# A change to a kernel

A Trainium2 kernel in raw Bass. Each change is traced through the code before it is run; then its result is given, and at the end why.

## The inputs

From the reference program:

~~~python
D_MODEL = 1024
BATCH = 1
SEQ = 512
DEPTH = 2
N_MIXERS = 2
N_POOL_GROUPS = 4
POOL_GROUP = D_MODEL // N_POOL_GROUPS
POOL_WINDOWS = (2, 4, 8, 16)
N_HEADS = 16
QK_NOPE = 64
QK_ROPE = 32
V_HEAD = 64
Q_LORA = D_MODEL // 4
KV_LORA = D_MODEL // 8
ROPE_THETA = 10000.0
D_FF = 11 * D_MODEL // 4
Q_BLOCK = 128
EPS = 1e-6
N_MOD = 9
N_POOL_LAYERS = (DEPTH + 1) // 2
N_MLA_LAYERS = DEPTH // 2
ATTN_SCALE = (QK_NOPE + QK_ROPE) ** -0.5
HEAD_DIM = 64
SB_HEADS = 8
SB_WIDTH = SB_HEADS * HEAD_DIM
NSA_HEADS = 8
NSA_KV_HEADS = 2
NSA_GROUP = NSA_HEADS // NSA_KV_HEADS
NSA_WIDTH = NSA_HEADS * HEAD_DIM
NSA_KV_WIDTH = NSA_KV_HEADS * HEAD_DIM
NSA_BRANCHES = 3
CMP_LEN = 32
CMP_STRIDE = 16
CMP_HIDDEN = 256
SEL_BLOCK = 64
SEL_TOP_N = 8
WINDOW = 512
NORM_EPS = 1e-6
FORCED_BONUS = 1e4
NEG_INF = -1e30
N_IN = 4 * SB_WIDTH + NSA_WIDTH + 6 * NSA_KV_WIDTH + NSA_BRANCHES * NSA_HEADS + NSA_WIDTH + 2 * D_MODEL
_drawn_inputs = setup_inputs
def setup_inputs(seed=0):
    out = dict(first_inputs(seed))
    for name, value in second_inputs(seed + 1).items():
        if name != "x":
            out[name + "_2"] = value
    return out
def setup_inputs(seed=0):
    import zlib
    import numpy as np
    out = dict(_drawn_inputs(seed))
    spreads = {}
    factors = {'pool_b': 3.956,
     'mla_q_norm': 6.183,
     'norm_g_2': 8.0,
     'q_norm_g_2': 8.0,
     'k_norm_g_2': 8.0,
     'cmp_pe_2': 8.0,
     'cmp_b1_2': 8.0}
    for name, (base, spread) in spreads.items():
        noise = np.random.default_rng([zlib.crc32(name.encode()), seed]).standard_normal(out[name].shape)
        drawn = base * np.exp(spread * noise) if base else spread * noise
        out[name] = __import__('jax').numpy.asarray(drawn.astype(out[name].dtype))
    for name, factor in factors.items():
        out[name] = (out[name] * factor).astype(out[name].dtype)
    return out
~~~

## The kernel

This version passes the check below. Parts that the changes do not touch are left out, as marked.

~~~python
from contextlib import ExitStack
import numpy as np
import concourse.bass as bass
from concourse import mybir
ALU = mybir.AluOpType
ACT = mybir.ActivationFunctionType
AXX = mybir.AxisListType.X
F32 = mybir.dt.float32
F32R = mybir.dt.float32r
I32 = mybir.dt.int32
P = 128
D = 1024
S = 512
NC = D // P
FF = 2816
NF = FF // P
UNIT = NC * P
RAW, RING, LEAD = 2, 4, 2
PAIRS = (NF - 2) // 2
# ... lines 20 to 41 left out
    def give(self, instruction, label):
        self.given += 1
        assert self.values[label] == self.given, (label, self.values[label], self.given)
        instruction.then_inc(self.sem, 1)
# ... lines 46 to 56 left out
        self.engine, self.sem, self.n = engine, sem, 0
# ... lines 58 to 81 left out
def kernel_program(nc, stream, ada, xT, params, consts, constsr, pool_band, mla_rope, rope_cst,
                   pos, w2, held, out, NU):
    col = param_columns()
    with ExitStack() as ctx:
# ... lines 86 to 107 left out
        par = at("par", [P, col.n])
        mod_base = top[0]
        mod = at("mod", [P, 18, NC])
        acol = at("acol", [P, NC])
        bcol = at("bcol", [P, NC])
        silu_c = at("silu_c", [P, NC])
# ... lines 114 to 139 left out
        ada_in_t = nc.alloc_sbuf_tensor_at("ada_in_t", [P, 8, D], F32, offset=region)
        ada_in_a = nc.alloc_sbuf_tensor_at("ada_in_a", [P, 4, D], F32, offset=a_base)
        ada_in_end = nc.alloc_sbuf_tensor_at("ada_in_end", [P, 2, D], F32, offset=a_base + 16 * 4 * S)
        ada_raw = at("ada_raw", [P, 2, D])
        silu_row = at("silu_row", [P, D])
        def first_block(c, which):
            n = 2 * c + which
            return (ada_in_t[:, n] if n < 8 else ada_in_a[:, n - 8] if n < 12 else
                    ada_in_end[:, n - 12] if n < 14 else ada_raw[:, n - 14])
# ... lines 149 to 175 left out
        z_hi = at("z_hi", [P, 4, D], F32R)
        z_lo = at("z_lo", [P, 4, D], F32R)
# ... lines 178 to 182 left out
        psum = ctx.enter_context(nc.psum_tensor("psum", [P, 8, S], F32))
# ... lines 184 to 188 left out
        c_loaded, small_loaded = sem("c_loaded"), sem("small_loaded")
# ... lines 190 to 192 left out
        shift_sums, columns_made, shift_by_dve = sem("shift_sums"), sem("columns_made"), sem("shift_by_dve")
        mod_biased = sem("mod_biased")
        row_spread, row_ready, mod_blocks = sem("row_spread"), sem("row_ready"), sem("mod_blocks")
# ... lines 196 to 219 left out
        value = Signal(sem("values"))
# ... lines 221 to 259 left out
        FFNS = ("ffn0", "ffn1", "ffn2", "ffn3")
# ... lines 261 to 289 left out
        def plan_ffn(L):
# ... lines 291 to 300 left out
            for q in range(2):
                value.plan((L, "silu", q))
# ... lines 303 to 315 left out
            for j in range(PAIRS):
# ... lines 317 to 324 left out
                value.plan((L, j, 1), (L, j, 2))
# ... lines 326 to 370 left out
        def split_hi(act, u):
# ... lines 372 to 377 left out
            act.activation(w_hi[:, u % RING], tile, ACT.Copy,
# ... lines 379 to 421 left out
        def dense_first(pe, L, u, g, units, lag=0):
# ... lines 423 to 454 left out
        def preload(act, function):
            if Preload.count:
                act.wait_ge(preloaded, Preload.count)
            act.activation(warm[:], eps[:, 0:1], function).then_inc(preloaded, 1)
            Preload.count += 1
        WIDE = 64
        def column_sums(pe, squares, b, place, first=False):
            for t in range(4):
                at_ = (4 * place + t) * WIDE
                mm = pe.matmul(psum[:, b, at_:at_ + WIDE], squares[:, t * P:(t + 1) * P], ones[:, 0:WIDE],
                               start=(first and t == 0), stop=True, skip_group_check=True)
            return mm
        def sum_columns(b, place):
            return psum[:, b, 4 * place * WIDE:4 * (place + 1) * WIDE:WIDE]
        def keep_busy(pe, b, count):
            for _ in range(count):
                pe.matmul(psum[:, b, 0:P], ident[:], ones[:], start=True, stop=True, skip_group_check=True)
        def spread_pe(pe, label, row, b):
            pe.wait_ge(inverses.sem, inverses.at(label))
            for t in range(4):
                mm = pe.matmul(psum[:, b, t * P:(t + 1) * P], stat[:, row, t:t + 1].broadcast_to((P, P)),
                               ident[:], start=(t == 0), stop=(t == 3), skip_group_check=True)
            spread.give(mm, label)
        def first_squares_act(act):
            for c in range(NC):
# ... lines 480 to 489 stand in the diff
            dve.wait_ge(sq_ready.sem, sq_ready.at(("ffn0", "pre", 0)))
            for c in range(1, NC):
                dve.wait_ge(sq_ready.sem, sq_ready.at(("ffn0", "pre", c)))
                op = dve.tensor_tensor(total, total, square_tiles[c], ALU.add)
                if c < NC - 1:
                    order.step(op)
                else:
                    x_squares.give(op, ("ffn0", "pre"))
        def full_root_act(act, L):
            act.wait_ge(sums.sem, sums.at((L, "pre", NC - 1)))
            roots.give(act.activation(stat[:, 3], sum_columns(4, 0), ACT.Sqrt, bias=eps[:, 0:1]), (L, "pre"))
        def full_pe(pe, L):
            pe.wait_ge(x_squares.sem, x_squares.at((L, "pre")))
            sums.give(column_sums(pe, square_tiles[0], 4, 0, first=True), (L, "pre", NC - 1))
        def gathered_pe(pe, L):
            for part, c in enumerate((NC - 2, NC - 1)):
                pe.wait_ge(x_squares.sem, x_squares.at((L, "pre", c)))
                sums.give(column_sums(pe, sq[:, part], 4, 0, first=(part == 0)), (L, "pre", c))
        def gather_dve(dve, order, L, c):
            def square(to):
                return dve.scalar_tensor_tensor(out=to, in0=X[:, c], scalar=1.0 / D, in1=X[:, c],
# ... lines 511 to 530 left out
        def pre_act(act, L, shift=None, between=None):
            for c in range(NC):
                act.wait_ge(scaled.sem, scaled.at((L, c)))
                if shift is None:
                    op = act.activation(h_hi[:, c], tb[:, c % 2], ACT.Copy)
                else:
                    op = act.activation(h_hi[:, c], tb[:, c % 2], ACT.Identity, bias=mod[:, shift, c:c + 1])
                part_hi.give(op, (L, c))
                if L in FFNS:
                    full.give(act.activation(h_full[:, c], tb[:, c % 2], ACT.Identity, bias=mod[:, shift, c:c + 1]),
# ... lines 541 to 550 left out
        def low_dve(dve, L, c, shift):
# ... lines 552 to 554 left out
            else:
                op = dve.scalar_tensor_tensor(out=h_lo[:, c], in0=tb[:, c % 2], scalar=mod[:, shift, c:c + 1],
                                              in1=h_hi[:, c].bitcast(F32), op0=ALU.add, op1=ALU.subtract)
            h_ready.give(op, (L, c))
        def column_dve(dve, own_order, to, gains, index, weight=1.0):
            dve.wait_ge(mod_biased, index - 1)
            own_order.step(dve.scalar_tensor_tensor(out=to[:], in0=mod[:, index], scalar=1.0, in1=gains,
# ... lines 562 to 564 left out
        def pre_dve(dve, L, columns, shift=None):
# ... lines 566 to 571 left out
        def post_chunk_act(act, L, n, g, y, scale=1.0 / 32, bias=0.0):
# ... lines 573 to 593 left out
        def post_chunk_dve(dve, own_order, L, n, g, y):
# ... lines 595 to 600 left out
            if L == "pool":
                b = col.at["pool_b"] + n
                op = dve.tensor_scalar(y(n), bank(g + n), par[:, b:b + 1], pool_col[:, 0, n:n + 1],
# ... lines 604 to 610 left out
            product = dve.scalar_tensor_tensor(out=rstd[:] if n == 0 else tb[:, 1], in0=X[:, n], scalar=2.0 / D,
# ... lines 612 to 685 left out
                own_order.link(dve.tensor_tensor(ta[:, c % 2], y(c), psum[:, 6], ALU.mult))
                moved[c] = own_order.n
            move(0)
            for c in range(NC):
                dve.wait_ge(own_order.sem, moved[c])
                x_ready.give(dve.tensor_tensor(X[:, c], X[:, c], ta[:, c % 2], ALU.add), (L, c))
                if c == 0:
                    dve.wait_ge(spread.sem, spread.at((F, "s")))
                else:
                    low_dve(dve, after, c - 1, shift)
                dve.wait_ge(x_ready.sem, x_ready.at((L, c)))
                scale_dve(dve, after, c, columns)
                if c + 1 < NC:
                    if c >= 1:
                        dve.wait_ge(x_ready.sem, x_ready.at((L, c - 1)))
                    move(c + 1)
            low_dve(dve, after, NC - 1, shift)
        def row_pe(pe):
            pe.wait_ge(value.sem, value.at("silu_c"))
            for k in range(NC):
                mm = pe.matmul(psum[:, k // 4, k % 4 * P:k % 4 * P + P], silu_c[:, k:k + 1].broadcast_to((P, P)),
                               ident[:], start=(k % 4 == 0), stop=(k % 4 == 3), skip_group_check=True)
            mm.then_inc(row_spread, 1)
        def shift_pe(pe, c):
            pe.wait_ge(first_loaded[c][0], 16)
            for k in range(NC):
                mm = pe.matmul(psum[:, 6, c:c + 1], first_block(c, 0)[:, k * P:k * P + P], silu_c[:, k:k + 1],
                               start=(k == 0), stop=(k == NC - 1), skip_group_check=True)
            mm.then_inc(shift_sums, 1)
        def columns_act(act, c):
            g = col.at["norm_g"] + c
            act.wait_ge(mod_blocks, c + 1)
            act.activation(acol[:, c:c + 1], mod[:, 1, c:c + 1], ACT.Identity, scale=par[:, g:g + 1],
                           bias=par[:, g:g + 1]).then_inc(columns_made, 1)
            made = c + 1 + sum(e < c for e in SHIFT_BY_PE)
            if c in SHIFT_BY_PE:
                b = col.at["ada_b"] + c
                act.wait_ge(shift_sums, SHIFT_BY_PE.index(c) + 1)
                act.activation(mod[:, 0, c:c + 1], psum[:, 6, c:c + 1], ACT.Identity,
                               bias=par[:, b:b + 1]).then_inc(columns_made, 1)
                made += 1
            else:
                act.wait_ge(shift_by_dve, c - sum(e < c for e in SHIFT_BY_PE) + 1)
            act.wait_ge(columns_made, made)
        def first_chunk_act(act, c):
            act.wait_ge(scaled.sem, scaled.at(("ffn0", c)))
            part_hi.give(act.activation(h_hi[:, c], h_full[:, c], ACT.Identity, scale=acol[:, c:c + 1],
                                        bias=mod[:, 0, c:c + 1]), ("ffn0", c))
            full.give(act.activation(h_full[:, c], h_full[:, c], ACT.Identity, scale=acol[:, c:c + 1],
                                     bias=mod[:, 0, c:c + 1]), ("ffn0", c))
        def dot_dve(dve, row, j, n):
# ... lines 737 to 745 stand in the diff
        def first_scale_dve(dve, c):
            scaled.give(dve.tensor_tensor(h_full[:, c], X[:, c], psum[:, 5], ALU.mult), ("ffn0", c))
        def first_low_dve(dve, c):
            dve.wait_ge(part_hi.sem, part_hi.at(("ffn0", c)))
            dve.wait_ge(full.sem, full.at(("ffn0", c)))
            h_ready.give(dve.tensor_tensor(h_lo[:, c], h_full[:, c], h_hi[:, c].bitcast(F32), ALU.subtract), ("ffn0", c))
        def first_chunks_dve(dve, u0):
            dve.wait_ge(spread.sem, spread.at(("ffn0", "pre")))
            first_scale_dve(dve, 0)
            split_lo(dve, u0)
            split_lo(dve, u0 + 1)
# ... lines 757 to 763 stand in the diff
                first_low_dve(dve, c - 1)
                if c == 2:
                    split_lo(dve, u0 + 3)
            combine_u_dve(dve, "ffn0")
            first_low_dve(dve, NC - 1)
        def ada_block_dve(dve, t):
            j, n = divmod(t, NC)
            dve.wait_ge(ada_loaded[t % 2], 16 * ((t - 2 * NC) // 2 + 1))
            row, b = ada_raw[:, t % 2], col.at["ada_b"] + NC * j
            dve.scalar_tensor_tensor(out=row, in0=row, scalar=1.0, in1=silu_row[:], op0=ALU.mult, op1=ALU.mult,
                                     accum_out=mod[:, j, n:n + 1]).then_inc(mod_blocks, 1)
            if n == NC - 1:
                dve.wait_ge(mod_blocks, NC * j)
                dve.tensor_tensor(mod[:, j], mod[:, j], par[:, b:b + NC], ALU.add).then_inc(mod_biased, 1)
        def gains(layer, sub):
            g = col.at["norm_g"] + 48 * layer + 16 * sub
            return lambda k: par[:, g + 8 * k:g + 8 * k + 8]
        POST = {"ffn0": (gains(0, 0), 2, 0.5, "pool"), "pool": (gains(0, 1), 5, 1.0, "ffn1"),
                "ffn1": (gains(0, 2), 8, 0.5, "ffn2"), "ffn2": (gains(1, 0), 11, 0.5, "mla"),
                "mla": (gains(1, 1), 14, 1.0, "ffn3"), "ffn3": (gains(1, 2), 17, 0.5, ("hy", 0))}
        PRE = {"pool": (gains(0, 1), 3), "ffn1": (gains(0, 2), 6), "ffn2": (gains(1, 0), 9),
               "mla": (gains(1, 1), 12), "ffn3": (gains(1, 2), 15)}
        def ahead(L):
            after = POST[L][3]
            return None if after == "pool" else own[after, "u"] + LEAD
        def post_columns(dve, own_order, L):
            own_gains, gate, weight, after = POST[L]
            column_dve(dve, own_order, bcol, own_gains(1), gate, weight)
            if L not in FFNS:
                next_columns(dve, own_order, L)
        def next_columns(dve, own_order, L):
            after = POST[L][3]
            if after in PRE:
                next_gains, shift = PRE[after]
                column_dve(dve, own_order, acol, next_gains(0), shift + 1)
        def follow(dve, own_order, L, y):
            after = POST[L][3]
            if after in PRE:
                post_dve(dve, own_order, L, y, after, acol, PRE[after][1])
            else:
# ... lines 804 to 823 stand in the diff
            return [tile[:, 2 * k + odd, HALF * second:HALF * second + HALF] for k in range(4)]
        def moving_h(odd, second):
            return list(zip(halves_of(h_hi, odd, second), halves_of(h_lo, odd, second)))
        def moving_t(x):
            return [(t_hi[:, x, k], t_lo[:, x, k]) for k in range(4)]
        def kept(name):
            return {"p1": std[:], "p5": rstd[:], "u2": sq[:, 0], "u3": sq[:, 1]}[name]
        def two(tile):
            return tile.rearrange("p (a n) -> p a n", a=2)
        def pair_pe(pe, L, j):
            u = own[L, j]
            of_a, of_b, of_c = pair_banks(j)
            def product(r, b, moving, first):
                pe.wait_ge(lo_ready, u + r + 1)
                for half in range(2):
                    mm = three_passes(pe, psum[:, b, HALF * half:HALF * half + HALF],
                                      unit_blocks(u + r, range(4 * half, 4 * half + 4)), moving,
                                      first=(first and half == 0), skip=True)
                prod.give(mm, ("u", u + r))
            def bank_free(name):
# ... lines 844 to 856 left out
            product(2, of_b, moving_t(T2), False)
            bank_free("g1")
            product(3, of_a, moving_h(1, 0), True)
            pe.wait_ge(snap.sem, snap.at((L, j, "u2")))
            if j == 0:
                pe.wait_ge(combined_lo.sem, combined_lo.at((L, T3)))
            product(4, of_b, moving_t(T3), False)
            product(5, of_c, moving_h(1, 1), False)
            pe.wait_ge(snap.sem, snap.at((L, j, "u3")))
            if j == 0:
                pe.wait_ge(combined_lo.sem, combined_lo.at((L, T4)))
            product(6, of_b, moving_t(T4), False)
        def first_chunks_pe(pe, L, u0, g0):
            late = {2: (0, 1), 3: (2,), 4: (3,), 5: (4,), 6: (5,), 7: (6, 7)}
            def chunk(m, c):
                if c == 0:
                    pe.wait_ge(lo_ready, u0 + m + 1)
                    free_bank(pe, g0 + m)
                mm = three_passes(pe, bank(g0 + m), unit_blocks(u0 + m, [c]), chunks_of(h_hi, h_lo, [c]),
                                  first=(c == 0), last=(c == NC - 1), skip=True)
# ... lines 877 to 884 stand in the diff
                for m in range(2, 4):
                    for late_c in late.get(c, ()):
                        chunk(m, late_c)
                if c < 2:
                    keep_busy(pe, 7, 6)
        def ffn_pe(pe, L):
            u0, g0 = own[L, "u"], own[L, "g"]
            if L == "ffn0":
                row_pe(pe)
                pe.wait_ge(small_loaded, 32)
                keep_busy(pe, 7, 12)
# ... lines 896 to 902 stand in the diff
            else:
                dense_first(pe, L, u0, g0, 4)
            for j in range(PAIRS):
                pair_pe(pe, L, j)
            u1, g1 = own[L, "down"], own[L, "gd"]
            for k in range(24):
                n, m = divmod(k, 3)
                ks = range(8 * m, min(8 * m + 8, NF))
                pe.wait_ge(lo_ready, u1 + k + 1)
                if n == 0:
                    pe.wait_ge(a_ready.sem, a_ready.at((L, ks[-1] // 2)))
                if m == 0:
                    free_bank(pe, g1 + n)
                    if n == 1:
                        pe.wait_ge(joined.sem, joined.at((L, PAIRS - 1, "m1")))
                    if n >= 4:
                        pe.wait_ge(sq_ready.sem, sq_ready.at((L, "post")) + 2 * (n - 4) + 1)
                mm = three_passes(pe, bank(g1 + n), unit_blocks(u1 + k, range(len(ks))),
                                  [(a_block_hi(q), a_lo[:, q]) for q in ks], first=(m == 0), last=(m == 2))
                prod.give(mm, ("u", u1 + k))
            post_pe(pe, L)
        def keep_act(act, L, j, name, r, until):
# ... lines 925 to 928 left out
            snap.give(act.activation(kept(name), psum[:, b], ACT.Copy), (L, j, name))
        def gate_act(act, L, j, side):
            act.wait_ge(joined.sem, joined.at((L, j, ("g1", "g2")[side])))
            value.give(act.activation(ta[:, side], ta[:, side], ACT.Silu), (L, j, side + 1))
        A_HI_AFTER = (0, 0, 0, 0, 1, 1, 2, 2, 4, 4, 6)
        def a_hi_act(act, L, i):
            act.wait_ge(prod.sem, prod.at(("u", own[L, PAIRS - 1] + A_HI_AFTER[i])))
# ... lines 936 to 939 left out
            a_hi_ready.give(act.activation(a_two_hi(i), a_two(i), ACT.Copy, scale=-1.0 if i else 1.0), (L, i))
# ... lines 941 to 945 left out
        def pair_act(act, L, j):
            u, final = own[L, j], j == PAIRS - 1
# ... lines 948 to 958 left out
            if final:
                a_hi_act(act, L, 2)
                a_hi_act(act, L, 3)
            split_hi(act, u + 7)
            if final:
                a_hi_act(act, L, 4)
            keep_act(act, L, j, "u3", 4, "m2")
            split_hi(act, u + 8)
            gate_act(act, L, j, 0)
            if final:
                a_hi_act(act, L, 5)
            split_hi(act, u + 9)
            gate_act(act, L, j, 1)
            if final:
                a_hi_act(act, L, 6)
                a_hi_act(act, L, 7)
        def combine_hi_act(act, L, x):
            act.wait_ge(combined.sem, combined.at((L, x)))
            combined_hi.give(act.activation(t_hi[:, x], t_sum[:, x], ACT.Copy), (L, x))
# ... lines 978 to 989 stand in the diff
            combine_hi_act(act, L, U)
            for q in range(2):
                split_hi(act, u0 + 4 + q)
                combine_hi_act(act, L, (T2, T3)[q])
                act.wait_ge(prod.sem, prod.at(("g", g0 + 2 * q)))
                value.give(act.activation(ta[:, q], bank(g0 + 2 * q), ACT.Silu), (L, "silu", q))
            split_hi(act, u0 + 6)
            combine_hi_act(act, L, T4)
            for j in range(PAIRS):
                pair_act(act, L, j)
            u1, g1 = own[L, "down"], own[L, "gd"]
            preload(act, ACT.Sqrt)
            for k in range(24):
                if k:
                    split_hi(act, u1 + k + LEAD)
                if k < 3:
                    a_hi_act(act, L, 8 + k)
                if k % 3 == 2:
                    post_chunk_act(act, L, k // 3, g1, y_ffn)
# ... lines 1009 to 1011 left out
        def sum_1_dve(dve, L, j):
            if j < PAIRS:
# ... lines 1014 to 1016 left out
        def sum_2_dve(dve, L, j):
            if j < PAIRS:
# ... lines 1019 to 1031 left out
        def products_dve(dve, L, j):
            q = 2 + 2 * j
            dve.wait_ge(value.sem, value.at((L, j, 2)))
# ... lines 1035 to 1038 left out
        def pair_dve(dve, L, j):
            u, final = own[L, j], j == PAIRS - 1
# ... lines 1041 to 1092 left out
        def plain_dve(dve, L, q):
            g = own[L, "g"] + 2 * q
            dve.wait_ge(value.sem, value.at((L, "silu", q)))
            dve.wait_ge(prod.sem, prod.at(("g", g + 1)))
            evac.give(dve.tensor_tensor(a[:, q], ta[:, q], bank(g + 1), ALU.mult), ("g", g))
        def ffn_dve(dve, own_order, L, gains, mods):
# ... lines 1099 to 1110 left out
            if ADA[L]:
                ada_blocks_dve(dve, L, 0, FIRST_ROWS[L])
            for j in range(PAIRS):
                pair_dve(dve, L, j)
            u1, g1 = own[L, "down"], own[L, "gd"]
            products_dve(dve, L, PAIRS - 1)
# ... lines 1117 to 1119 left out
            for k in range(24):
# ... lines 1121 to 1125 left out
                if k == 23 and L == "ffn1":
                    sum_1_dve(dve, "ffn2", 0)
                if k == 21:
                    next_columns(dve, own_order, L)
                if k % 3 == 2:
                    post_chunk_dve(dve, own_order, L, k // 3, g1, y_ffn)
            follow(dve, own_order, L, y_ffn)
        def add_weights(pool, L, j):
            if j < PAIRS:
                pool.wait_ge(*own[L, j, "a21"])
                pool.wait_ge(summed.sem, summed.at((L, j, 1)))
                pool.dma_start(xr[:, 0], stream[home[L, j, "a11"][2]], accum_op=ALU.add).then_inc(added, 16)
        def ada_piece(pool, t):
            if t == 2 * NC:
                pool.wait_ge(shift_by_dve, NC - len(SHIFT_BY_PE))
            else:
                pool.wait_ge(mod_blocks, t - 1 - NC)
            pool.dma_start(ada_raw[:, t % 2], ada[t]).then_inc(ada_loaded[t % 2], 16)
        def ffn_pool(pool, L):
            add_weights(pool, L, 0)
            t = ADA[L][0] * NC + (0 if L == "ffn0" else 2) if ADA[L] else 18 * NC
            if ADA[L]:
                for _ in range(FIRST_ROWS[L] + (2 if L == "ffn0" else 0)):
# ... lines 1149 to 1155 stand in the diff
                add_weights(pool, L, j + 1)
            if ADA[L]:
                for t in range(t, min((ADA[L][-1] + 1) * NC + 2, 18 * NC)):
                    ada_piece(pool, t)
        def ffn_sp(sp, L):
            u = own[L, "u"]
            if L != "ffn0":
                fetch(sp, u)
                fetch(sp, u + 1)
            if L == "ffn3":
                fetch(sp, u + 2)
                fetch(sp, u + 3)
                sp.wait_ge(prod.sem, prod.at(("u", u - 1)))
            for name in ("a21", "a22", "last"):
                fetch(sp, (L, 0, name))
            if L not in ("ffn0", "ffn3"):
                fetch(sp, u + 2)
                fetch(sp, u + 3)
            for j in range(PAIRS):
                fetch(sp, (L, j, "a11"))
# ... lines 1176 to 1223 left out
        def pool_act(act, L, before):
# ... lines 1225 to 1228 left out
            for n in range(8):
                if n == 4:
                    act.wait_ge(stage_loaded, 16)
                    part_hi.give(act.activation(band_hi[:], band[:], ACT.Copy), (L, "band"))
# ... lines 1233 to 1241 left out
        def pool_dve(dve, own_order, L):
# ... lines 1243 to 1251 left out
            own_order.link(dve.tensor_tensor(pool_col[:, 0], bcol[:], par[:, scale:scale + NC], ALU.mult))
            own_order.step(dve.tensor_scalar(pool_col[:, 1], par[:, scale:scale + NC], 1.0 / 32, None, ALU.mult))
            scaled.give(dve.tensor_tensor(pool_col[:, 2], pool_col[:, 1], par[:, b:b + NC], ALU.mult), (L, "columns"))
# ... lines 1255 to 1264 left out
            sum_1_dve(dve, "ffn1", 0)
# ... lines 1266 to 1327 left out
        def softmax_act(act, L, A, extra):
            last = 4 * A["tasks"]
            def hi(k):
# ... lines 1331 to 1336 left out
                turned_hi.give(act.activation(
                    A["place"](0, t, rows, n, i),
                    psum[0:rows, 6 + k % 2, 0:n * P].rearrange("p (a n) -> p a n", n=P), ACT.Copy), (L, k))
# ... lines 1340 to 1404 left out
        def evac_split_act(act, g, hi, factor=1.0):
            act.wait_ge(prod.sem, prod.at(("g", g)))
            evac_hi.give(act.activation(hi, bank(g), ACT.Copy, scale=factor), g)
# ... lines 1408 to 1548 left out
        def mla_extra(L):
# ... lines 1550 to 1569 left out
            def high(act, kind, p):
# ... lines 1571 to 1573 left out
                if kind == "v":
# ... lines 1575 to 1577 left out
                    evac_hi.give(act.activation(vt_hi[:, p % 2, :, 0:3:2, :], values_view(g), ACT.Copy), g)
                elif kind == "pv":
                    evac_split_act(act, g, on_hi[:, p])
                else:
                    act.wait_ge(prod.sem, prod.at(("g", g)))
                    for side, (rows, slot, hi, _) in enumerate(heads(kind, p)):
                        op = act.activation(hi[rows, slot], bank(g)[rows], ACT.Copy,
# ... lines 1585 to 1696 left out
        def split_value_act(act, label, src, hi, factor=1.0):
            act.wait_ge(scaled.sem, scaled.at(label))
            part_hi.give(act.activation(hi, src, ACT.Copy, scale=factor), label)
# ... lines 1700 to 1702 left out
        def mla_act(act, order, L):
            u, g = own[L, "u"], own[L, "g"]
            def zeros(c):
                tile = (qt_hi, qt_lo, kt_hi, kt_lo)[c // 2]
                rows, first = ((slice(96, 128), 0), (slice(0, 32), 1))[c % 2]
                act.activation(tile[rows, first:4:2], ones[rows, 0:1].unsqueeze(2).broadcast_to((32, 2, S)), ACT.Copy, scale=0.0)
            pre_act(act, L, 12, between=zeros)
            for tile in (vt_hi, vt_lo):
                op = act.activation(tile[:, :, :, 1, :].rearrange("p a b n -> p (a b) n"),
                                    ones[:, 0:1].unsqueeze(2).broadcast_to((P, 8, 64)), ACT.Copy, scale=0.0)
# ... lines 1713 to 1727 left out
            for rows, first in ((slice(64, 96), 0), (slice(32, 64), 1)):
                op = act.activation(kt_hi[rows, first:4:2], tb[rows, 1:2].broadcast_to((32, 2, S)), ACT.Copy)
# ... lines 1730 to 1741 left out
        def out_act(act, L, u, g, y):
            preload(act, ACT.Sqrt)
# ... lines 1744 to 1752 left out
        def mla_dve(dve, order, L):
# ... lines 1754 to 1764 left out
            for c in range(2):
                scaled.give(dve.scalar_tensor_tensor(out=ta[:, c], in0=lat[:, c], scalar=par[:, qn + c:qn + c + 1],
                                                     in1=psum[:, 6], op0=ALU.mult, op1=ALU.mult), (L, "cq", c))
            dve.wait_ge(spread.sem, spread.at((L, "nkv")))
            scaled.give(dve.scalar_tensor_tensor(out=tb[:, 0], in0=lat[:, 2], scalar=par[:, kn:kn + 1],
# ... lines 1770 to 1942 left out
        def plan_hybrid(l):
# ... lines 1944 to 1961 left out
            for c in range(4):
                plan_unit(cur.g)
                evac.plan(("g", group()))
                value.plan((L, "za", c))
# ... lines 1966 to 2033 left out
            value.plan((L, "trig", 0), (L, "trig", 1), (L, "zb", 0), (L, "zb", 3), (L, "hid", 0), (L, "gates"),
# ... lines 2035 to 2220 left out
        def sb_out_act(act, L, p):
            act.wait_ge(evac.sem, evac.at(("g", own[L, "sbg", p])))
            part_hi.give(act.activation(ya_hi[:, p], rstd[:], ACT.Copy), (L, "ya", p))
        def sb_dve(dve, order, L):
# ... lines 2225 to 2250 left out
            def out(p, phase):
                g = own[L, "sbg", p]
                if phase == 0:
# ... lines 2254 to 2256 left out
                    dve.wait_ge(value.sem, value.at((L, "za", p)))
# ... lines 2258 to 2342 left out
        def merge_act(act, L, k):
            for f in merge_ends(k - 1):
# ... lines 2345 to 2348 left out
                if kind == "ga":
                    if i >= 2:
                        act.wait_ge(filled.sem, filled.at((L, MERGE.index(("a", i - 2, unit - i % 2 - 1)))))
# ... lines 2352 to 2370 left out
        def merge_dve(dve, L, k):
            for f in merge_ends(k - 1):
                kind, i, unit = MERGE[f]
                if kind == "a":
                    dve.wait_ge(prod.sem, prod.at(("f", L, f)))
                    dve.wait_ge(gated.sem, gated.at((L, MERGE.index(("ga", i, unit - 2 + i % 2)))))
# ... lines 2377 to 2385 left out
        def nsa_extra(L):
            def copy_low_act(act, x):
# ... lines 2388 to 2391 left out
                evac_hi.give(act.activation(low_part[HALVES[x % 2], 0], sparse_out(x)[HALVES[1 - x % 2]], ACT.Copy), g)
# ... lines 2393 to 2398 left out
            def gate_dve(dve, c):
                dve.wait_ge(evac.sem, evac.at(("g", own[L, "ng", 2 * c + 1])))
                dve.wait_ge(value.sem, value.at((L, "zb", c)))
                scaled.give(dve.tensor_tensor(rstd[:], rstd[:], zb[:, c], ALU.mult), (L, "yz", c))
            def gated_high_act(act, c):
                act.wait_ge(scaled.sem, scaled.at((L, "yz", c)))
                part_hi.give(act.activation(nq_hi[:, c], rstd[:], ACT.Copy), (L, "yb", c))
# ... lines 2406 to 2446 left out
        def item_gain(l, n):
# ... lines 2448 to 2450 left out
            return par[:, c:c + 1]
        def item_act(act, l, n):
# ... lines 2453 to 2457 left out
            sq_ready.give(act.activation(item(n)[0], bank(g), ACT.Copy, scale=item_gain(l, n)), (L, "n", n))
# ... lines 2459 to 2479 left out
        def inverses_act(act, L):
            act.wait_ge(rstd_ready.sem, rstd_ready.at((L, "n")))
            part_hi.give(act.activation(inv_hi[0:2 * ITEMS], rstd[0:2 * ITEMS], ACT.Copy), (L, "inv"))
# ... lines 2483 to 2503 left out
        def item_hi_act(act, L, n):
            act.wait_ge(scaled.sem, scaled.at((L, "rot", n)))
            for rows, side in SIDES:
                if n < 4:
                    op = act.activation((nq_first, nq_second)[side][rows, n], item_scaled(n)[rows], ACT.Copy)
                    continue
                for half in (rows, OTHER[side]):
                    op = act.activation(keys_hi[half, side, n - 4], item_scaled(n)[rows], ACT.Copy)
# ... lines 2512 to 2560 left out
        def key_hi_act(act, L):
            act.wait_ge(scaled.sem, scaled.at((L, "rot", 6)))
            for rows, side in SIDES:
                op = act.activation(kc_hi[rows, side], tb[rows, 1, KEY["turned"]], ACT.Copy)
# ... lines 2565 to 2573 left out
        def hybrid_pe(pe, l):
# ... lines 2575 to 2615 left out
            def compressed(kv):
                to = g + G_W[kv]
                pe.wait_ge(value.sem, value.at((L, "hid", kv)))
# ... lines 2619 to 2697 left out
        def hybrid_act(act, order, l, before):
# ... lines 2699 to 2712 left out
            for c in range(8):
                split_hi(act, u + c + RING)
                if l == 0 and c == 1:
                    act.wait_ge(stage_loaded, own[L, "loaded0"])
                    part_hi.give(act.activation(crr[:], cload[:], ACT.Copy), "crr")
# ... lines 2718 to 2723 left out
                for rows, side in SIDES:
                    op = act.activation(sb_keys(c - 4)[0][rows, side], bank(g + c)[rows], ACT.Copy)
                evac_hi.give(op, g + c)
            for c in range(4):
                split_hi(act, u + 8 + c + RING)
                act.wait_ge(evac.sem, evac.at(("g", g + 8 + c)))
                value.give(act.activation(za[:, c], za[:, c], ACT.Silu), (L, "za", c))
# ... lines 2731 to 2733 left out
            for t in range(4):
                act.wait_ge(prod.sem, prod.at(("g", g + 12 + t)))
                evac_hi.give(act.activation(
                    va_hi[:, t, :, 0:3:2, :], bank(g + 12 + t).rearrange("p (a b n) -> p a b n", a=4, b=2),
                    ACT.Copy), g + 12 + t)
# ... lines 2739 to 2745 left out
            def trig(k):
                act.wait_ge(scaled.sem, scaled.at((L, "angle", k)))
                value.give(act.activation((rsin, rcos)[k][:], flat((tb, sq)[k], TAB), ACT.Sin), (L, "trig", k))
            def gate_hidden(n):
                act.wait_ge(evac.sem, evac.at(("g", g + G_Z[n])))
                value.give(act.activation(zb[:, ZB[n]], zb[:, ZB[n]], ACT.Silu), (L, "zb", ZB[n]))
            def hidden_silu(kv):
                b1 = col.at["cmp_b1"] + 4 * l + 2 * kv
                act.wait_ge(evac.sem, evac.at(("g", g + G_T[kv])))
                act.activation(hid[:, 0], hid[:, 0], ACT.Silu, bias=par[:, b1:b1 + 1])
                value.give(act.activation(hid[:, 1], hid[:, 1], ACT.Silu, bias=par[:, b1 + 1:b1 + 2]),
# ... lines 2757 to 2759 left out
            part_hi.give(act.activation(pick[0:2 * ITEMS].rearrange("p (a b) -> p a b", b=64),
                                        ident[0:2 * ITEMS, 0:2 * ITEMS].unsqueeze(2).broadcast_to((2 * ITEMS, 2 * ITEMS, 64)),
                                        ACT.Copy), (L, "pick"))
# ... lines 2763 to 2765 left out
            act.wait_ge(value.sem, value.at((L, "trig", 1)))
# ... lines 2767 to 2799 left out
            for t in range(4):
                act.wait_ge(prod.sem, prod.at(("g", g + G_N + t)))
                evac_hi.give(act.activation(
                    nv[:, t, :, 0:4:3, :],
                    bank(g + G_N + t)[:, 0:256].rearrange("p (a b n) -> p a b n", a=2, b=2), ACT.Copy), g + G_N + t)
# ... lines 2805 to 2809 left out
            value.give(act.activation(gt[:], gt[:], ACT.Sigmoid), (L, "gates"))
# ... lines 2811 to 2820 left out
            evac_hi.give(act.activation(vc[0:NCMP, 0:4:3, :],
                                        bank(g + G_W[1])[0:NCMP, 0:P].rearrange("p (a n) -> p a n", a=2),
                                        ACT.Copy), g + G_W[1])
# ... lines 2824 to 2831 left out
            preload(act, ACT.Sqrt)
            for n in range(NC):
                split_hi(act, u + n + LEAD)
        def tables_dve(dve, order, L):
# ... lines 2836 to 2859 left out
            dve.wait_ge(value.sem, value.at((L, "trig", 1)))
            order.step(dve.tensor_scalar(rsin[:], rsin[:], rc[:, 1:2], None, ALU.mult))
        def hybrid_dve(dve, order, l):
# ... lines 2863 to 2865 left out
            if l == 1:
                full_dve(dve, L)
                pre_dve(dve, L, par[:, ng:ng + 8])
# ... lines 2869 to 2909 left out
            order.link(dve.tensor_scalar(qgain[:], par[:, c:c + 1], 0.125, None, ALU.mult))
# ... lines 2911 to 2921 left out
            for kv in range(2):
                pe_col = col.at["cmp_pe"] + 32 * l + 16 * kv
                dve.wait_ge(evac.sem, evac.at(("g", g + kv)))
                for side in range(2):
                    for a in range(2):
                        blocks_of = zk[:, kv, side].rearrange("p (j b) -> p b j", b=8)[:, :, a:a + 31]
                        dst = f_sum[kv][:].rearrange("p (q s j) -> p q s j", q=16, s=2)[:, 8 * a:8 * a + 8, side]
                        op = dve.tensor_tensor(dst, blocks_of,
                                               par[:, pe_col + 8 * a:pe_col + 8 * a + 8].unsqueeze(2).broadcast_to((P, 8, 31)),
# ... lines 2931 to 2978 left out
            dve.wait_ge(value.sem, value.at((L, "gates")))
# ... lines 2980 to 3025 left out
        value.plan("silu_c")
        plan_ffn("ffn0")
        plan_pool("pool")
        plan_ffn("ffn1")
        plan_ffn("ffn2")
# ... lines 3031 to 3041 left out
        def _(sp):
# ... lines 3043 to 3046 left out
            sp.dma_start(par[:, NC:], params[:, NC:]).then_inc(small_loaded, 16)
            for c in range(NC):
                for which in (1, 0):
                    sp.dma_start(first_block(c, which), ada[NC * which + c]).then_inc(first_loaded[c][which], 16)
# ... lines 3051 to 3054 left out
            for u in range(own["pool", "u"], own["ffn1", "u"]):
                fetch(sp, u)
            ffn_sp(sp, "ffn1")
            ffn_sp(sp, "ffn2")
# ... lines 3059 to 3070 left out
        def _(pool):
            ffn_pool(pool, "ffn0")
            add_squares_gpsimd(pool, "pool")
            ffn_pool(pool, "ffn1")
            ffn_pool(pool, "ffn2")
# ... lines 3076 to 3078 left out
                by_dve = own[("hy", l), "u"] + RING
                if l:
                    lows_gpsimd(pool, first, by_dve)
                merge_units = own[("hy", l), "uf"] + LEAD
                lows_gpsimd(pool, by_dve + DVE_LOWS, merge_units)
                first = merge_units + MERGE_UNITS
            lows_gpsimd(pool, first, own["units"])
        @block.tensor
        def _(pe):
            pe.wait_ge(c_loaded, 32)
            ffn_pe(pe, "ffn0")
            pool_pe(pe, "pool")
            ffn_pe(pe, "ffn1")
            ffn_pe(pe, "ffn2")
            mla_pe(pe, "mla")
            ffn_pe(pe, "ffn3")
            hybrid_pe(pe, 0)
            hybrid_pe(pe, 1)
        @block.scalar
        def _(act):
# ... lines 3099 to 3106 stand in the diff
            split_hi(act, 1)
            ffn_act(act, "ffn0", 0)
            pool_act(act, "pool", "ffn0")
            ffn_act(act, "ffn1", 6)
            ffn_act(act, "ffn2", 9)
            mla_act(act, order, "mla")
            ffn_act(act, "ffn3", 15)
            hybrid_act(act, order, 0, "ffn3")
            hybrid_act(act, order, 1, ("hy", 0))
        @block.vector
        def _(dve):
            order = Chain(dve, dve_own)
            for g in range(4):
                evac.give(dve.memset(eps[:, 2 * g:2 * g + 2], EPS), ("g", g))
# ... lines 3121 to 3128 stand in the diff
            ffn_dve(dve, order, "ffn2", gains(1, 0), 9)
            mla_dve(dve, order, "mla")
            ffn_dve(dve, order, "ffn3", gains(1, 2), 15)
            hybrid_dve(dve, order, 0)
            hybrid_dve(dve, order, 1)
def mla_units(units, blocks, w_in, w_uq, w_uk, w_uv, w_o):
    f = np.float32
    rotary = np.tile(w_in[:, 384:416], (1, 4))
    latents = blocks(np.concatenate([w_in[:, :384], rotary], 1))
    nope = w_uq[:, :, :64].reshape(256, 1024)
    turning = [4 * r + h for r in range(4) for h in (3, 1, 0, 2)]
    rope = w_uq[:, turning, 64:].reshape(256, 512)
    queries = units(blocks(nope))
    keys = units(w_uk.reshape(P, 8, P).transpose(1, 0, 2))
    values = w_uv.reshape(1, P, UNIT)
    return [units(latents), units(blocks(rope)), queries[:1], keys, values, queries[1:],
            units(blocks(w_o))]
def hybrid_units(units, blocks, w_in, cmp_w1, w_up_a, w_up_b, w_out):
    f = np.float32
    names = ("sb_q", "sb_k", "sb_v", "sb_z", "n_q", "n_kc", "n_vc", "n_ks", "n_vs", "n_kw", "n_vw",
             "n_gate", "n_z", "gate_a", "gate_b")
    widths = (512, 512, 512, 512, 512, 128, 128, 128, 128, 128, 128, 24, 512, D, D)
# ... lines 3151 to 3217 left out
def kernel(x, c, ada_w, ada_b, norm_g, ffn_w_in, ffn_w_out, pool_w, pool_b, pool_scale, mla_w_in,
# ... lines 3219 to 3238 left out
        first = units(np.stack([gate, up], 1)[:2])
        pairs = [units(np.concatenate([m[q, half::2], m[q + 1, half::2]]))
                 for q in range(2, NF, 2) for m in (gate, up) for half in range(2)]
        down = blocks(w_out)
        second = np.concatenate([units(down[n]) for n in range(NC)])
        return [first, *pairs, second]
    def pool_units():
        w = a_(pool_w)[0]
        return [w.reshape(2, 4, P, 2 * P).transpose(0, 2, 1, 3).reshape(2, P, UNIT)]
    stages = ffn_units(0, 0) + pool_units() + ffn_units(0, 1) + ffn_units(1, 0)
    stages += mla_units(units, blocks, *(a_(v)[0] for v in (mla_w_in, mla_w_uq, mla_w_uk, mla_w_uv, mla_w_o)))
    stages += ffn_units(1, 1)
    for layer in range(2):
        stages += hybrid_units(units, blocks, *(a_(v)[layer] for v in (w_in_2, cmp_w1_2, w_up_a_2, w_up_b_2, w_out_2)))
    stream = np.concatenate(stages)
    def columns(v):
        return a_(v).reshape(-1, P).T
    doubled = lambda v: np.concatenate([v, v], -1)
    params = np.concatenate([
        columns(c), columns(ada_b), columns(norm_g), columns(pool_b), columns(pool_scale),
# ... lines 3259 to 3265 stand in the diff
    inputs = {"stream": stream, "ada": ada, "xT": xT, "params": params}
    inputs.update(tables)
    inputs["pos"] = np.broadcast_to(a_(positions_2), (P, S))
    w2 = a_(cmp_w2_2).reshape(2, 2, 2, P, 64)
    gap = np.zeros((2, 2, P, 64), f)
    inputs["w2"] = np.concatenate([gap, w2[:, 0], gap, w2[:, 1]], -1).transpose(0, 2, 1, 3)
    nc = bacc.Bacc("TRN2", target_bir_lowering=False, num_devices=1)
    arrays, aps = {}, {}
    for name, v in inputs.items():
        arrays[name + "_in"] = np.ascontiguousarray(v)
        aps[name] = nc.dram_tensor(name + "_in", v.shape, mybir.dt.from_np(v.dtype),
                                   kind="ExternalInput").ap()
    out = nc.dram_tensor("out_x", (P, NC, S), F32, kind="ExternalOutput").ap()
    held = nc.dram_tensor("x_held", (P, NC, S), F32, kind="Internal").ap()
    kernel_program(nc, held=held, out=out, NU=len(stream), **aps)
    r = run_bass_kernel_spmd(nc, [arrays], core_ids=[0])
    return r.results[0]["out_x"].transpose(2, 1, 0).reshape(1, S, D)
~~~

## The check

Each version is built for the chip and then run in the instruction-level simulator with its race detector on. The run must end, and the outputs must be finite and agree with the reference within bounds. A version can fail by a data race, a semaphore race, a deadlock, NaN or inf, wrong values, a read of memory that it has not written, or a refusal by the build. The simulator fills memory that was never written with NaN and refuses most reads of bytes that still belong to an earlier tile. The race detector takes semaphore waits and drains, with what follows from them, as order. Queue order serves between TensorE's matmuls and transposes, except in the row-tile case below; on another engine it does not order a compute instruction's write after an earlier compute instruction's read, whatever the distance. It also counts as data races, when nothing orders them, two engines on one PSUM bank and 32-partition quadrant, reads included; two matmuls from different row tiles of one tiling mode into one bank and quadrant; and two Pool instructions in which different Q7 cores both read or both write the same 16 partitions, the cores being counted from each operand's start partition. A wait on an engine's compute instruction covers its earlier compute instructions. Most reads of SBUF or PSUM bytes last written under another tensor's name are refused, padding included.

## Change 1, to the kernel above

~~~diff
--- before.py
+++ after.py
@@ -480,10 +480,12 @@
                 if c % 2 == 0:
                     act.wait_ge(x_loaded[c // 2], 16)
                 sq_ready.give(act.activation(square_tiles[c], X[:, c], ACT.Square, scale=1.0 / 32), ("ffn0", "pre", c))
-                if c == 3:
-                    act.wait_ge(row_spread, 1)
-                    act.activation(silu_row[:, 0:S], psum[:, 0], ACT.Copy)
-                    act.activation(silu_row[:, S:D], psum[:, 1], ACT.Copy).then_inc(row_ready, 1)
+                if c == 1:
+                    act.wait_ge(c_loaded, 32)
+                    value.give(act.activation(silu_c[:], par[:, 0:NC], ACT.Silu), "silu_c")
+            act.wait_ge(row_spread, 1)
+            act.activation(silu_row[:, 0:S], psum[:, 0], ACT.Copy)
+            act.activation(silu_row[:, S:D], psum[:, 1], ACT.Copy).then_inc(row_ready, 1)
             full_root_act(act, "ffn0")
         def first_squares_dve(dve, order):
             total = square_tiles[0]
@@ -737,9 +739,10 @@
             b = col.at["ada_b"] + NC * j + n
             return dve.tensor_tensor_reduce(out=row, in0=row, in1=silu_row[:], op0=ALU.mult, op1=ALU.add, scale=1.0,
                                             scalar=par[:, b:b + 1], accum_out=mod[:, j, n:n + 1])
-        def first_dots_dve(dve, c):
+        def first_scale_dot_dve(dve, c):
             dve.wait_ge(first_loaded[c][1], 16)
             dot_dve(dve, first_block(c, 1), 1, c).then_inc(mod_blocks, 1)
+        def first_shift_dot_dve(dve, c):
             if c not in SHIFT_BY_PE:
                 dve.wait_ge(first_loaded[c][0], 16)
                 dot_dve(dve, first_block(c, 0), 0, c).then_inc(shift_by_dve, 1)
@@ -757,7 +760,8 @@
             first_low_dve(dve, 0)
             for c in range(1, NC):
                 first_scale_dve(dve, c)
-                first_dots_dve(dve, c)
+                first_scale_dot_dve(dve, c)
+                first_shift_dot_dve(dve, c)
                 if c == 1:
                     split_lo(dve, u0 + 2)
                     continue
@@ -804,20 +808,21 @@
                 g = col.at["norm_g_2"]
                 post_dve(dve, own_order, L, y, after, par[:, g:g + 8], None)
         ADA = {"ffn0": range(2, 8), "ffn1": range(8, 13), "ffn2": range(13, 18), "ffn3": ()}
-        SHIFT_BY_PE = (0, 1, 3, 5)
-        FIRST_ROWS = {"ffn0": 2, "ffn1": 0, "ffn2": 0}
-        DOWN_ROWS = {"ffn0": (0, 1, 1, 1, 1, 1, 1, 2, 1, 1, 2, 2, 1, 2, 1, 2, 2, 1, 2, 1, 2, 0, 0, 0),
+        SHIFT_BY_PE = (1, 2, 4, 6)
+        FIRST_PAIR = {"ffn0": 1, "ffn1": 0, "ffn2": 0}
+        FIRST_ROWS = {"ffn0": 0, "ffn1": 0, "ffn2": 0}
+        DOWN_ROWS = {"ffn0": (0, 1, 1, 2, 2, 1, 2, 2, 1, 2, 2, 1, 2, 2, 1, 2, 2, 1, 2, 2, 1, 0, 0, 0),
                      "ffn1": (0, 1, 1, 1, 1, 1, 1, 1, 1, 1, 2, 1, 1, 1, 1, 1, 1, 2, 1, 1, 1, 0, 0, 0)}
         DOWN_ROWS["ffn2"] = DOWN_ROWS["ffn1"]
         def ada_blocks_dve(dve, L, first, count):
             for t in range(NC * ADA[L][0] + first, NC * ADA[L][0] + first + count):
                 ada_block_dve(dve, t)
         def ada_pair_dve(dve, L, j, m):
-            if ADA[L] and j < PAIRS - 1:
-                ada_blocks_dve(dve, L, FIRST_ROWS[L] + 2 * j + m, 1)
+            if ADA[L] and FIRST_PAIR[L] <= j < PAIRS - 1:
+                ada_blocks_dve(dve, L, FIRST_ROWS[L] + 2 * (j - FIRST_PAIR[L]) + m, 1)
         def ada_down_dve(dve, L, k):
             if ADA[L]:
-                ada_blocks_dve(dve, L, FIRST_ROWS[L] + 2 * (PAIRS - 1) + sum(DOWN_ROWS[L][:k]), DOWN_ROWS[L][k])
+                ada_blocks_dve(dve, L, FIRST_ROWS[L] + 2 * (PAIRS - 1 - FIRST_PAIR[L]) + sum(DOWN_ROWS[L][:k]), DOWN_ROWS[L][k])
         def pair_banks(j):
             return (0, 2, 1) if j % 2 else (7, 4, 5)
         def halves_of(tile, odd, second):
@@ -877,8 +882,8 @@
                 if c == NC - 1:
                     prod.give(mm, ("u", u0 + m))
             for c in range(NC):
-                if c in SHIFT_BY_PE[1:]:
-                    shift_pe(pe, c)
+                if c in (0, 1, 3, 5):
+                    shift_pe(pe, c + 1)
                 pe.wait_ge(h_ready.sem, h_ready.at((L, c)))
                 for m in range(2):
                     chunk(m, c)
@@ -896,7 +901,6 @@
                 full_pe(pe, L)
                 keep_busy(pe, 7, 4)
                 spread_pe(pe, (L, "pre"), 5, 5)
-                shift_pe(pe, 0)
                 keep_busy(pe, 7, 8)
                 pe.wait_ge(row_ready, 1)
                 first_chunks_pe(pe, L, u0, g0)
@@ -978,12 +982,13 @@
         def ffn_act(act, L, shift):
             u0, g0 = own[L, "u"], own[L, "g"]
             if L == "ffn0":
-                preload(act, ACT.Silu)
                 for c in range(NC):
                     columns_act(act, c)
                     first_chunk_act(act, c)
                     if c < 2:
                         split_hi(act, u0 + 2 + c)
+                    if c == 2:
+                        preload(act, ACT.Silu)
             else:
                 pre_act(act, L, shift)
                 preload(act, ACT.Silu)
@@ -1149,7 +1154,7 @@
                     ada_piece(pool, t)
                     t += 1
             for j in range(PAIRS):
-                if ADA[L] and j < PAIRS - 1:
+                if ADA[L] and FIRST_PAIR[L] <= j < PAIRS - 1:
                     ada_piece(pool, t)
                     ada_piece(pool, t + 1)
                     t += 2
@@ -3099,8 +3104,6 @@
             order = Chain(act, act_own)
             act.dma_start(par[:, 0:NC], params[:, 0:NC]).then_inc(c_loaded, 16)
             act.dma_start(ident[:], consts[:, IDENT * P:(IDENT + 1) * P]).then_inc(c_loaded, 16)
-            act.wait_ge(c_loaded, 32)
-            value.give(act.activation(silu_c[:], par[:, 0:8], ACT.Silu), "silu_c")
             act.wait_ge(evac.sem, 4)
             first_squares_act(act)
             split_hi(act, 0)
@@ -3121,8 +3124,9 @@
             first_squares_dve(dve, order)
             dve.wait_ge(small_loaded, 32)
             dve.wait_ge(row_ready, 1)
-            first_dots_dve(dve, 0)
+            first_scale_dot_dve(dve, 0)
             full_dve(dve, "ffn0")
+            first_shift_dot_dve(dve, 0)
             ffn_dve(dve, order, "ffn0", gains(0, 0), 0)
             pool_dve(dve, order, "pool")
             ffn_dve(dve, order, "ffn1", gains(0, 2), 6)
@@ -3259,7 +3263,7 @@
         columns(mla_q_norm), columns(mla_kv_norm), columns(norm_g_2), columns(doubled(a_(q_norm_g_2))),
         columns(doubled(a_(k_norm_g_2))), columns(cmp_b1_2), columns(cmp_pe_2)], 1)
     ada = np.array(a_(ada_w).transpose(0, 2, 1)).reshape(144, P, D)
-    for n in (0, 1, 3, 5):
+    for n in (1, 2, 4, 6):
         ada[n] = a_(ada_w)[0, :, n * P:(n + 1) * P].reshape(NC, P, P).transpose(1, 0, 2).reshape(P, D)
     xT = a_(x)[0].T.reshape(NC, P, S).transpose(1, 0, 2)
     tables = constants()
~~~

### Trace

1. The diff, hunk by hunk.
- `first_squares_act`: the `silu_c` Silu moves in after square c = 1; the two `silu_row` copies (banks 0, 1; `row_spread`, `row_ready`) move after the loop.
- `first_dots_dve` splits into `first_scale_dot_dve` (`mod_blocks`) and `first_shift_dot_dve` (`shift_by_dve`).
- `first_chunks_dve` calls both halves in the old order.
- `SHIFT_BY_PE` becomes (1, 2, 4, 6); `FIRST_PAIR` is new; `FIRST_ROWS` and `DOWN_ROWS` of ffn0 and the block indices change.
- `first_chunks_pe`: `shift_pe(pe, c + 1)` at c in (0, 1, 3, 5), bank 6.
- `ffn_pe`: `shift_pe(pe, 0)` is removed.
- `ffn_act`: the Silu `preload` moves to c = 2.
- `ffn_pool`: pieces start at `FIRST_PAIR[L]`.
- Scalar block: the `c_loaded` wait and the Silu leave.
- Vector block: scale dot 0, `full_dve`, then shift dot 0.
- Host: blocks (1, 2, 4, 6) of `ada` get the TensorE layout.

2. The moved Silu. It keeps `act.wait_ge(c_loaded, 32)` and is still the first `value.give`, matching `value.plan("silu_c")`. `row_pe` waits on that label, and `shift_pe` follows `row_pe` on TensorE. `row_pe` needs no square, so the `row_spread` wait after the loop is met.

3. The later `silu_row` copies. `full_pe` now can write bank 4 while ScalarE reads banks 0 and 1; the banks differ. Before `first_chunks_pe` stands `pe.wait_ge(row_ready, 1)`, which covers both copies. VectorE waits on `row_ready` before its first dot. `row_ready` depends only on ScalarE's squares and `row_pe`, so no cycle forms.

4. Block counts for ffn0. PAIRS = 10, and `ADA["ffn0"]` holds 6 × 8 = 48 blocks, t = 16 to 63. Pairs j = 1 to 8 give 16 blocks, offsets 0 to 15. The new `DOWN_ROWS` sums 0+1+1 = 2, then six groups (2,2,1) = 30, total 32. The down offset starts at 2 × (10 − 1 − 1) = 16 and ends at 48. The count is exact. For ffn1 and ffn2, `FIRST_PAIR` is 0 and nothing changes.

5. Pool pieces. ffn0 loads 0 + 2 pieces first, t = 16 and 17. Piece 16 waits `shift_by_dve` ≥ 8 − 4 = 4, given by c = 0, 3, 5, 7. Piece 17 waits `mod_blocks` ≥ 8. `ada_raw[:, 0]` is n = 14 (c = 7, shift, read by VectorE since 7 is not in the set) and `ada_raw[:, 1]` is n = 15 (scale dot 7); both overwrites are covered. Trip j = 0 loads nothing. Trip j = 1 loads t = 18, 19, waiting `mod_blocks` ≥ 9 and 10, given by blocks 16 and 17 in VectorE's pair 1. Trip j = 8 loads 32, 33, waiting on blocks 30, 31 of pair 8. Earlier the trip j pieces 20 + 2j also waited on blocks of pair j, so `add_weights(pool, L, j + 1)` sits behind blocks of the same pair; the position of `ada_pair_dve` inside `pair_dve` is left out. The tail loop runs t = 34 to 65 against the down blocks.

6. `columns_act` counts. c = 0: not in the set, waits `shift_by_dve` ≥ 1, `made` = 1. c = 1: `shift_sums` ≥ 1, `made` = 3, after increments acol 0, acol 1, shift 1. c = 2: `shift_sums` ≥ 2, `made` = 3 + 1 + 1 = 5. c = 3: `shift_by_dve` ≥ 3 − 2 + 1 = 2. c = 7: 7 − 4 + 1 = 4, `made` = 12. All agree with the givers. The host set equals `SHIFT_BY_PE`, and block 0 keeps the row layout that `dot_dve` needs.

7. Deadlock in the first chunks. `shift_pe(1)` needs only `first_loaded[1][0]`. `shift_pe(2)` follows chunk 0, which needs `h_ready` 0, hence `columns_act(0)`, hence shift dot 0, issued before `ffn_dve`. `shift_pe(4)` comes at c = 3, after `h_ready` 2, and `columns_act(4)` is not needed for `h_ready` 2 or 3. `shift_pe(6)` at c = 5 behaves alike. Each wait can be met.

8. Bank 6, the old order. TensorE writes `psum[:, 6, c:c + 1]`; ScalarE reads the same column in `columns_act`. The Trainium skill, "PSUM — Partial Sum Buffer", states that two engines on one bank and quadrant collide even at disjoint columns, and the check counts such a pair as a race. Before the change `shift_pe(1)` came at c = 1, after the `h_ready` 0 wait, which follows ScalarE's read of column 0. `shift_pe(3)` came after `h_ready` 2, which follows the read of column 1, and `shift_pe(5)` after `h_ready` 4, which follows the read of column 3. Every next write was ordered after the last read.

9. Bank 6, the new order. TensorE runs `shift_pe(1)`, waits `h_ready` 0, runs chunks (0, 0) and (1, 0) and `keep_busy` on bank 7, then at c = 1 runs `shift_pe(2)` before `pe.wait_ge(h_ready.sem, h_ready.at((L, 1)))`. ScalarE reads `psum[:, 6, 1:2]` in `columns_act(1)` after `shift_sums` ≥ 1. Is `shift_pe(2)` ordered after that read? Its own wait is the DMA semaphore `first_loaded[2][0]`. `h_ready` 0 comes from `first_low_dve(dve, 0)`, which waits on `part_hi` and `full` of chunk 0; these are ScalarE instructions of `first_chunk_act(0)`, earlier than `columns_act(1)`. `lo_ready` ≥ u0 + 1 and u0 + 2 come from `split_lo(u0)` and `split_lo(u0 + 1)`, tied to `split_hi(act, 0)` and `split_hi(act, 1)`, both before `ffn_act`. `free_bank` is left out; in the same chunks it serves banks g0 and g0 + 1, and `evac` for groups 0 to 3 is given by the opening memsets. No printed wait reaches `columns_act(1)`. In the other direction the read waits only for count 1 of `shift_sums`, not for `shift_pe(2)`. Eight matmuls into bank 6, on all 128 partitions, are therefore unordered with ScalarE's read of bank 6, column 1.

10. The later shifts. `shift_pe(4)` follows `h_ready` 2, given after `part_hi` of chunk 2, which follows the read of column 2. `shift_pe(6)` follows `h_ready` 4 and the read of column 4. Those two pairs are ordered. The `start=(k == 0)` matmul clears bits, not data, so column 1 keeps its sum.

11. The moved `preload`. It writes `warm`, as the first preload without a `preloaded` wait, and reads `eps`, covered by `act.wait_ge(evac.sem, 4)`. The number of preloads in the program is unchanged. Shift dot 0 waits on `first_loaded[0][0]` and writes `mod[:, 0, 0:1]`, which ScalarE reads after `shift_by_dve` ≥ 1.

12. Weighing. Counts, layouts and waits of steps 2 to 7 hold, so a refusal by the build or wrong values is unlikely. The pair in step 9 has no ordering on any schedule and is met in the first chunks of ffn0, before any changed pool trip. The run should stop with a data race on PSUM bank 6 between `shift_pe(pe, 2)` and the ScalarE read of column 1 in `columns_act(act, 1)`.

Verdict before the run: it fails with a data race (chance of passing: 6 in 100).

### Result

The version failed with a data race.

~~~text
PsumBankConflict: PSUM bank conflict (core 0): PE WRITE(psum) and the earlier Activation READ(psum) both use PSUM bank 6, partitions 0-31, and nothing orders them: the earlier instruction is Activation instruction #22 and engine PE is only synchronized with Activation instructions through #19.
Prior Instruction I-20537 : ACT Activation wait:S[shift_sums]>=1 out=[dt.float32@mod_61_set+1:[[144, 128], [1, 1]]] in=[dt.float32@psum_set+3073:[[4096, 128], [1, 1]], dt.float32@par_60_set+9:[[363, 128], [1, 1]], 1, 0] func=ActivationFunctionType.Identity  update:S[columns_made]++1
Current Instruction I-1917 :  PE Matmult wait:S[first_loaded2_0]>=16 out=[dt.float32@psum_set+3074:[[4096, 128], [1, 1]]] in=[dt.float32@silu_c_64_set:[[8, 128], [1, 1]], dt.float32@ada_in_t_83_set+4096:[[8192, 128], [1, 128]]] start_tensor_calc=True stop_tensor_calc=False tile_size=(128, 128) tile_position=(0, 0) 
~~~

## Trying a fix

Step 9 found this fault. The message's PE Matmult, waiting on `first_loaded2_0`, is `shift_pe(pe, 2)`; the Activation read waiting `shift_sums` >= 1 is `columns_act(act, 1)`, number 22, while PE knows Activation only through 19. That read raises `columns_made` to 3, the count TensorE lacks.

~~~diff
--- before.py
+++ after.py
@@ -883,4 +883,6 @@
                     prod.give(mm, ("u", u0 + m))
             for c in range(NC):
+                if c == 1:
+                    pe.wait_ge(columns_made, 3)
                 if c in (0, 1, 3, 5):
                     shift_pe(pe, c + 1)
~~~

Count 3 is acol 0, acol 1 and shift 1, so the bank 6 read ends before `shift_pe(pe, 2)`. Increment 4 follows ScalarE's own wait for 3, so the count is not racy. No cycle forms: `columns_act(act, 1)` needs scale dot 1 and `shift_pe(pe, 1)`, both independent of the blocked matmuls. Shifts 4 and 6 are already ordered. The remaining risk is a hidden second fault in left-out lines, such as the changed ffn0 block positions or reuse of the first blocks' memory. Chance of passing: 80 in 100.

The patched version passed the check.

The run confirms the repair in the simulator; the patched version was not run on a chip. It cures the fault: TensorE now waits until the column 1 read has completed before `shift_pe(pe, 2)`. The wait gives up the overlap of that shift with scale dot 1 and with `columns_act(act, 1)`, both of which count 3 follows, and the shift stays ahead of the `h_ready` 1 wait. The printed code shows no other place to mend, and the left-out lines that the forecast feared gave no second fault.

## Why change 1 failed

The deciding rule is in the Trainium skill, "PSUM — Partial Sum Buffer": two engines must not use one bank and quadrant at once, even at disjoint columns; the message applies it. Before the change `shift_pe` 1, 3 and 5 were protected by the `h_ready` 0, 2 and 4 waits, which follow the reads of columns 0, 1 and 3.

On a chip such an overlap raises `PSUM_COLLISION` and can give the reader wrong data, by the same page (not run).

The trace in hindsight. Step 9 decided it and holds. It rested on the left-out `free_bank` and `split_lo`; the message settles that doubt, since nothing there carried TensorE's knowledge of ScalarE as far as the read. Step 10 holds too: shifts 4 and 6 needed no new wait in the patched version. Step 5 rested on the left-out place of `ada_pair_dve` in `pair_dve`; the patched version has the same pool order and its simulator run ended with right values, which also bears out the counts of steps 4 and 6.

To carry over. When a matmul group is moved ahead of a wait or its index set changes, list for its PSUM bank and quadrants each write and each access by another engine, and check that a wait before the next write follows the other engine's last access. Different columns of one bank and quadrant give no protection.
